# A change to a kernel

A Trainium2 kernel in raw Bass. Each change is traced through the code before it is run; then its result is given, and at the end why.

## The inputs

From the reference program:

~~~python
D_MODEL = 1024
BATCH = 1
SEQ = 1024
DEPTH = 1
DEC_BATCH = 1
DEC_SEQ = 32
PAST_LEN = 512
CHUNK = 64
D_PLE = 256
D_MIX = D_MODEL
D_A = D_MIX // 4
H_A = 4
GMLP_CHUNK = 128
D_B = D_MIX // 4
CONV_W = 3
D_C = D_MIX // 2
H_C = 4
DV_C = D_C // H_C
DK_C = DV_C // 2
GATE_RANK = 16
GATE_TAU = 16.0
D_FF = 2816
EPS = 1e-6
SPLIT_SIZES = (D_A, D_A, D_B, D_B, D_B, H_C * DK_C, H_C * DK_C, D_C, D_C, GATE_RANK)
P_TOT = sum(SPLIT_SIZES)
SPLIT_IDX = tuple(int(s) for s in np.cumsum(SPLIT_SIZES)[:-1])
kernel_name = "hybrid_streaming_gmlp_conv_gla_step"
_drawn_inputs = setup_inputs
def setup_inputs(seed: int = 0) -> dict:
    key = jax.random.key(seed)
    ks = jax.random.split(key, 32)
    def nrm(k, shape, scale=1.0):
        return jax.random.normal(k, shape, jnp.float32) * scale
    def gain(k, shape):
        return 1.0 + 0.05 * jax.random.normal(k, shape, jnp.float32)
    return {
        "x_prompt": nrm(ks[0], (BATCH, SEQ, D_MODEL)),
        "x_sample": nrm(ks[1], (DEC_BATCH, DEC_SEQ, D_MODEL)),
        "p_prompt": nrm(ks[2], (DEPTH, BATCH, SEQ, D_PLE)),
        "p_sample": nrm(ks[3], (DEPTH, DEC_BATCH, DEC_SEQ, D_PLE)),
        "state_conv": nrm(ks[4], (DEPTH, DEC_BATCH, CONV_W - 1, D_B)),
        "state_gla": nrm(ks[5], (DEPTH, DEC_BATCH, H_C, DK_C, DV_C), 0.5),
        "norm_ffn1": gain(ks[6], (DEPTH, D_MODEL)),
        "w_ffn1_gate": nrm(ks[7], (DEPTH, D_MODEL, D_FF), D_MODEL ** -0.5),
        "w_ffn1_up": nrm(ks[8], (DEPTH, D_MODEL, D_FF), D_MODEL ** -0.5),
        "w_ffn1_down": nrm(ks[9], (DEPTH, D_FF, D_MODEL), D_FF ** -0.5),
        "norm_mix": gain(ks[10], (DEPTH, D_MODEL)),
        "w_in": nrm(ks[11], (DEPTH, D_MODEL, P_TOT), D_MODEL ** -0.5),
        "w_s": nrm(ks[12], (DEPTH, H_A, GMLP_CHUNK, GMLP_CHUNK), GMLP_CHUNK ** -0.5),
        "b_s": 1.0 + 0.01 * jax.random.normal(ks[13], (DEPTH, H_A, GMLP_CHUNK), jnp.float32),
        "conv_w": nrm(ks[14], (DEPTH, CONV_W, D_B), CONV_W ** -0.5),
        "w_gate2": nrm(ks[15], (DEPTH, GATE_RANK, H_C * DK_C), GATE_RANK ** -0.5),
        "b_gate2": nrm(ks[16], (DEPTH, H_C * DK_C), 0.1),
        "gla_norm": gain(ks[17], (DEPTH, D_C)),
        "w_o": nrm(ks[18], (DEPTH, D_MIX, D_MODEL), D_MIX ** -0.5),
        "norm_ffn2": gain(ks[19], (DEPTH, D_MODEL)),
        "w_ffn2_gate": nrm(ks[20], (DEPTH, D_MODEL, D_FF), D_MODEL ** -0.5),
        "w_ffn2_up": nrm(ks[21], (DEPTH, D_MODEL, D_FF), D_MODEL ** -0.5),
        "w_ffn2_down": nrm(ks[22], (DEPTH, D_FF, D_MODEL), D_FF ** -0.5),
        "norm_ple": gain(ks[23], (DEPTH, D_MODEL)),
        "w_ple_gate": nrm(ks[24], (DEPTH, D_MODEL, D_MODEL), D_MODEL ** -0.5),
        "w_ple_proj": nrm(ks[25], (DEPTH, D_PLE, D_MODEL), D_PLE ** -0.5),
        "final_norm": gain(ks[26], (D_MODEL,)),
    }
def setup_inputs(seed=0):
    import zlib
    import numpy as np
    out = dict(_drawn_inputs(seed))
    spreads = {}
    factors = {'b_s': 8.0, 'gla_norm': 3.966, 'norm_ffn2': 3.879, 'norm_ple': 8.0}
    for name, (base, spread) in spreads.items():
        noise = np.random.default_rng([zlib.crc32(name.encode()), seed]).standard_normal(out[name].shape)
        drawn = base * np.exp(spread * noise) if base else spread * noise
        out[name] = __import__('jax').numpy.asarray(drawn.astype(out[name].dtype))
    for name, factor in factors.items():
        out[name] = (out[name] * factor).astype(out[name].dtype)
    return out
~~~

## The kernel

This version passes the check below. Parts that the changes do not touch are left out, as marked.

~~~python
from contextlib import ExitStack
import concourse.bass as bass
from concourse import mybir
P = 128
F32 = mybir.dt.float32
F32R = mybir.dt.float32r
ALU = mybir.AluOpType
ACT = mybir.ActivationFunctionType
def hybrid_trunk(nc, a, o):
    (y_prompt, y_sample, conv_prompt, gla_prompt, conv_sample, gla_sample, v_sample) = o
    depth, batch, seq, d_ple = a["p_prompt"].shape
    _, dec_batch, dec, d = a["x_sample"].shape[0:1] + a["x_sample"].shape[0:1] + a["x_sample"].shape[1:]
    assert depth == 1 and batch == 1 and dec_batch == 1
    ff = a["w_ffn1_gate"].shape[2]
    T = seq + dec
    KT = d // P
    FT = ff // P
    NB = 3
    TB = T // NB
    assert TB * NB == T and TB <= 512 and FT % 2 == 0
    NTILE = seq // P
    heads, dk, dv = a["state_gla"].shape[2:]
    L = 64
    NPAIR = heads // 2
# ... lines 25 to 29 left out
    assert dec <= L and 2 * dk == P and dv == P and d_a == 2 * P
    COL_U, COL_VA, COL_B, COL_C, COL_X, COL_Q, COL_K, COL_V, COL_R = 0, 2, 4, 6, 8, 10, 12, 14, 18
# ... lines 32 to 34 left out
    PAIRS = FT // 2
    KP = KT // 2
    HT, TQ = T // 2, T // 4
    assert FT % 2 == 0 and KT % 2 == 0 and TQ * 4 == T and 2 * TQ == HT
    NPROD = 7
    HI_AT = (1, 2, 4, 3, 5, 6, 7)
    LO_AT = (1, 2, 5, 3, 4, 6, 7)
    CHUNKS = [(0, 4), (4, 8), (8, PAIRS)]
    NQ = KT // 2
    UP_UNITS = 2 * PAIRS
# ... lines 45 to 69 left out
    g_wo = [take((SET_A, SET_B)[j % 2]) for j in range(KT)]
    u_wo = [take_unit(g) for g in g_wo]
    g_gate = [take(SET_A) for _ in range(KT)]
# ... lines 73 to 80 stand in the diff
    def xg_before(norm):
        return {1: 0, 3: KT}[norm]
    NROUND = 3
# ... lines 84 to 92 left out
    def made(u, idx, i=0):
# ... lines 94 to 111 left out
    for n, (idx, only) in enumerate(order):
# ... lines 113 to 129 left out
    with ctx:
# ... lines 131 to 140 left out
        ident = at("ident", [P, P])
# ... lines 142 to 144 left out
        eps = at("eps", [P, 1])
        ss = at("ss", [P, NTILE + 1])
        rcol = at("rcol", [P, NTILE + 1])
        ricol = at("ricol", [P, NTILE + 1])
# ... lines 149 to 169 left out
        hq = at("hq", [P, NPROD, HT], F32, x_at + KT // 2 * T * 4)
# ... lines 171 to 195 left out
        bias = at("bias", [P, NPAIR, P])
# ... lines 197 to 240 left out
        or_samples = at("or_samples", [P, heads, dec], F32, RING + 3 * T * 4)
        assert or_samples.manual_sbuf_range[1] <= a_t.manual_sbuf_range[1] and 3 * ZW <= 4 * T
        ps = ctx.enter_context(nc.psum_tensor("ps", [P, 8, 512], F32))
# ... lines 244 to 246 left out
        hop = nc.dram_tensor("h_ops", [PAIRS, P, NPROD, HT], F32).ap()
# ... lines 248 to 368 left out
        last_scaled = sem("last_scaled")
        last_added = sem("last_added")
        sq_summed = sem("sq_summed")
        sq_and_gain = sem("sq_and_gain")
        fin_mean = sem("fin_mean")
        fin_root = sem("fin_root")
# ... lines 375 to 378 left out
        outs = [sem(f"outs{i}") for i in range(4)]
        state_out = sem("state_out")
        block = ctx.enter_context(nc.Block())
        def banks(s):
            return ps[:, SETS[s]:SETS[s] + NB, 0:TB]
# ... lines 384 to 394 left out
        def x_block(k, t, m=None):
            cs = slice((t - 1) * HT, t * HT)
            if m is None:
                return x[:, k - 1:KT:2, cs]
            return x[:, 2 * m + k - 1, cs]
# ... lines 400 to 411 left out
        def last_of_chunk(u):
            n = u % UNITS
            return n == UP_UNITS - 1 or (n > UP_UNITS and (n - UP_UNITS) % NQ == NQ - 1 and n < UNITS - 1)
# ... lines 415 to 420 left out
        def over_token_tiles(eng, body):
# ... lines 422 to 426 left out
            body(NTILE // 2, 0, dec)
        r_sample = ps[:, SETS[SET_A], TB:TB + dec]
        r_sample_ffn = ps[:, 4, TB:TB + dec]
        def r_banks(norm):
            return 0 if norm == 0 else 6
        def r_sample_of(norm):
            if norm == 0:
                return ps[:, 2, TB:TB + dec]
            return {1: r_sample, 2: r_sample_ffn, 3: ps[:, 3, TB:TB + dec]}[norm]
        def x_tokens(t):
            if t == NTILE:
                return xin_s[0:dec, :]
# ... lines 439 to 450 left out
        def y_out(t):
            return wpst[:, t % 2, :] if t % 4 < 2 else wst[t % 2][:].rearrange("p a b -> p (a b)")
# ... lines 453 to 456 left out
        def x_ps(t):
            b = X_BANKS[t]
            if t == NTILE:
                return ps[:, b, 0:KT * dec].rearrange("p (j n) -> p j n", n=dec)
# ... lines 461 to 463 left out
        def rows_of(t):
            return slice(t * P, min(t * P + P, T))
# ... lines 466 to 475 left out
        def fin_bank(t):
            return (6, 0, 2, 6, 0, 2, 6, 0, 4)[t]
# ... lines 478 to 484 stand in the diff
            if t in FIN_BY_DVE:
                eng.wait_ge(fin_dve, FIN_BY_DVE.index(t) + 1)
# ... lines 487 to 497 stand in the diff
                ("gla_norm", heads), ("conv_w", 6), ("state_conv", 4), ("b_gate2", 2), ("final_norm", KT)]
        row_of, n_rows = {}, 0
# ... lines 500 to 519 left out
        def _(sp):
            def load(n, src, dst=None):
# ... lines 522 to 528 left out
                sp.dma_start(staged(n)[:] if dst is None else dst, src).then_inc(w_landed[b], 16)
            def column_tile(w, cs):
                return w[0, :, cs].rearrange("(k p) n -> p k n", p=P)
            def load_up(u, w, cs, i=0):
                if not (isinstance(i, int) and u + 2 * i < 2):
                    sp.wait_ge(wop_lo, nth(NPROD, u - 1, 0, i))
                sp.dma_start(wpair[u % 2][:], column_tile(w, cs)).then_inc(wp_landed[u % 2], 16)
            def load_down(u, wd):
# ... lines 537 to 539 left out
                sp.dma_start(wpair[u % 2][:, 0:2 * (p1 - p0)],
                             column_tile(wd[:, p0 * 2 * P:p1 * 2 * P], slice(q * 2 * P, q * 2 * P + 2 * P))
                             ).then_inc(wp_landed[u % 2], 16)
            def load_h(f, c, n0, n1):
                p0, p1 = CHUNKS[c]
                u = UNITS * f + UP_UNITS + NQ * c - 1
                sp.wait_ge(hop_out, 16 * (PAIRS * f + p1))
# ... lines 547 to 550 left out
            def store_h(f, i):
                sp.wait_ge(t_set, 4 * (PAIRS * f + 1) + 4 * i)
                sp.dma_start(hop[bass.ds(i, 1), :, :, :].rearrange("o p q n -> p (o q) n"), hq[:]
                             ).then_inc(hop_out, 16)
            def ffn(f, wg, wu, wd):
# ... lines 556 to 558 left out
                with sp.Fori(0, PAIRS - 1) as i:
                    cs = bass.ds(i * 2 * P + 2 * P, 2 * P)
                    load_up(u + 2, wg, cs, i)
                    load_up(u + 3, wu, cs, i)
# ... lines 563 to 568 left out
                store_h(f, PAIRS - 1)
                sp.wait_ge(hop_out, 16 * PAIRS * (f + 1))
# ... lines 571 to 588 left out
            def load_x(t):
                src = a["x_prompt"][0, t * P:t * P + P, :] if t < NTILE else a["x_sample"][0]
                sp.dma_start(x_tokens(t), src).then_inc(x_in[t], 16)
            def load_first(n):
                cs = slice((n - 1) * P, n * P)
                sp.dma_start(wpair[0][:, :, cs], column_tile(ffn_w1[0], cs)).then_inc(w0_landed[n - 1], 16)
# ... lines 595 to 602 left out
            load_up(1, ffn_w1[1], slice(0, 2 * P))
# ... lines 604 to 608 left out
            load(u_gl, column_tile(a["w_in"], slice(COL_GL, COL_GL + rank)),
                 dst=wst[u_gl % 2][:, :, 0:rank])
            tiles = [COL_VA, COL_VA + 1, COL_Q, COL_Q + 1, COL_K, COL_K + 1, COL_V, COL_V + 1,
                     COL_V + 2, COL_V + 3] + [COL_B + i for i in range(6)] + [COL_U, COL_U + 1] + \
                    [COL_R + i for i in range(heads)]
            for i, c in enumerate(tiles):
                load(u_va[0] + i, column_tile(a["w_in"], slice(c * P, c * P + P)))
                if i == 1:
# ... lines 617 to 623 left out
                    for h in range(heads):
                        sp.dma_start(bias[64 * (h % 2):64 * (h % 2) + 64, h // 2, :],
# ... lines 626 to 638 left out
            sp.dma_start(v_sample[0, 0], va_n[0:dec, :]).then_inc(state_out, 16)
# ... lines 640 to 645 left out
            for j in range(KT):
# ... lines 647 to 649 left out
                load(u_wo[j], column_tile(a["w_o"], slice(j * P, j * P + P)))
# ... lines 651 to 655 left out
                if j == 5:
                    load_up(UNITS, ffn_w2[0], slice(0, 2 * P))
            sp.wait_ge(full[g_wo[-1][0]], g_wo[-1][1] + 1)
            load_up(UNITS + 1, ffn_w2[1], slice(0, 2 * P))
# ... lines 660 to 663 left out
            for j in range(KT):
                load(u_ple[j], column_tile(a["w_ple_gate"], slice(j * P, j * P + P)))
                if j == 1:
# ... lines 667 to 669 left out
                    sp.dma_start(pnat[0:dec, NTILE, :], a["p_sample"][0, 0]).then_inc(p_in, 16)
                    sp.wait_ge(prod, made(2 * UNITS - 1, 4))
                    sp.dma_start(wpst[:], a["w_ple_proj"][0].rearrange("(k p) n -> p k n", p=P)
                                 ).then_inc(p_in, 16)
            for t in range(NTILE + 1):
                wait_evicted(sp, t)
# ... lines 676 to 682 stand in the diff
        @block.gpsimd
        def _(pool):
# ... lines 685 to 690 left out
            def w_sums(u, i=0):
                npair = pairs_of(u)
                m = slice(0, npair)
# ... lines 694 to 721 left out
            pool.memset(eps[:], EPS).then_inc(ones_set, 1)
            pool.memset(ident[:], 0.0).then_inc(ones_set, 1)
            pool.wait_ge(ones_set, 3)
            pool.affine_select(out=ident[:], in_=ident[:], compare_op=ALU.not_equal, fill=1.0, base=0,
# ... lines 726 to 730 left out
            pool.memset(reset[:].rearrange("p (b n) -> p b n", n=dec)[:, 0:T // dec:L // dec, 0:1], 0.0
# ... lines 732 to 808 left out
        def _(act):
# ... lines 810 to 821 left out
            def x_square(t):
                w = P if t < NTILE else dec
# ... lines 824 to 841 left out
            def first_norm_roots():
                act.wait_ge(x_sq, NTILE + 1)
                act.activation(rcol[:, 0:NTILE], ss[:, 0:NTILE], ACT.Sqrt, bias=eps[:], scale=1.0 / d)
                act.activation(rcol[0:dec, NTILE:NTILE + 1], ss[0:dec, NTILE:NTILE + 1], ACT.Sqrt,
                               bias=eps[0:dec], scale=1.0 / d).then_inc(rms_set, 1)
# ... lines 847 to 851 left out
            def norm_log(norm):
                act.wait_ge(r_full, norm + 1)
                act.activation(r[:, seq:T], r_sample_of(norm), ACT.Ln, bias=eps[:])
                act.activation(r[:, 0:seq].rearrange("p (b n) -> p b n", b=2),
                               ps[:, r_banks(norm):r_banks(norm) + 2, :], ACT.Ln, bias=eps[:]).then_inc(log_set, 1)
# ... lines 857 to 859 left out
            def w_op_hi(u, idx, i=0):
                npair = pairs_of(u)
                if idx in (0, 1, 6):
                    n, k = {0: (1, 1), 1: (1, 2), 6: (2, 2)}[idx]
                    wait_w_pair(act, u, n, i)
                    src = w_block(u, n, k, npair)
                else:
                    act.wait_ge(s_sum, nth(4, u, {3: 1, 2: 2, 4: 3, 5: 4}[idx], i))
                    src = wr_raw[idx][:, 0:npair]
                if u % UNITS > 0:
                    act.wait_ge(prod, made(u - 1, idx, i))
                act.activation(wr_hi[idx][:, 0:npair], src, ACT.Copy).then_inc(wop_hi, 1)
# ... lines 872 to 896 left out
            def first_sum(u, idx, dst, i=0):
                act.wait_ge(prod, made(u, idx, i))
                act.activation(two(dst), product_of(u, idx), ACT.Copy).then_inc(act_rd, 1)
            def silu(q):
                act.activation(sr[:, q, :], sr[:, q, :], ACT.Silu).then_inc(silu_set, 1)
            def h_part_hi(u, n):
                c = chunks_before(u)
                p0, p1 = chunk_of(u)
                f = u // UNITS
                act.wait_ge(hop_in[n], 16 * (c + 1))
                act.activation(x_op_hi(f, n)[:, 0:p1 - p0], x_op_raw(f, n)[:, KP - (p1 - p0):KP], ACT.Copy
                               ).then_inc(hop_hi, 1)
            def gate(f, it, i=0):
                u, k = UNITS * f + 2 * it, PAIRS * f + it
                act.wait_ge(h_set, 3 * (k - 1) + 1 + 3 * i)
                first_sum(u, 0, sr[:, 0, :], i)
# ... lines 913 to 915 left out
                first_sum(u, 2, sr[:, 1, :], i)
                act.wait_ge(g_set, gated(k, 1, i))
                silu(0)
                first_sum(u, 3, sr[:, 2, :], i)
# ... lines 920 to 928 left out
            def up(f, it, i=0, last=False):
                u, k = UNITS * f + 2 * it + 1, PAIRS * f + it
# ... lines 931 to 934 left out
                first_sum(u, 0, hq[:, 0, :], i)
                w_op_hi(u + 1, 0, i)
# ... lines 937 to 945 stand in the diff
                    h_part_hi(u + 1, 1)
                w_op_hi(u + 1, 2, i)
# ... lines 948 to 957 stand in the diff
                norm = 2 * f + 1
                before = w - (DOWN_UNITS - NQ)
                for idx in (0, 1, 3, 2, 4, 5, 6):
                    if first_of_chunk(u) and idx < 2:
# ... lines 962 to 972 stand in the diff
                        square(norm, 2 * (before - 1) + idx // 3)
                    if before == NQ - 1:
# ... lines 975 to 997 left out
            def ffn_rest(f):
                if f > 0:
                    up(f, 0)
                with act.Fori(0, PAIRS - 2) as i:
                    gate(f, 1, i)
                    up(f, 1, i)
                gate(f, PAIRS - 1)
                up(f, PAIRS - 1, last=True)
                for w in range(DOWN_UNITS):
                    down(f, w)
            def first_gate_end(f):
# ... lines 1009 to 1017 left out
                act.wait_ge(g_set, gated(PAIRS * f, 1))
                silu(0)
                w_op_hi(u + 1, 5)
                act.wait_ge(g_set, gated(PAIRS * f, 2))
                silu(2)
                w_op_hi(u + 1, 6)
                act.wait_ge(g_set, gated(PAIRS * f, 3))
# ... lines 1025 to 1070 left out
            first_sum(1, 0, hq[:, 0, :])
# ... lines 1072 to 1076 left out
            first_sum(1, 2, hq[:, 3, :])
# ... lines 1078 to 1083 left out
            first_sum(1, 3, hq[:, 5, :])
# ... lines 1085 to 1103 left out
            for c in range(NPAIR):
                s, use = g_z[c]
                act.wait_ge(full[s], use + 1)
                act.activation(mix[:, KE + c, :].rearrange("p (b n) -> p b n", b=NB), banks(s), ACT.Abs,
                               bias=cols[:, row_of["b_gate2"] + c:row_of["b_gate2"] + c + 1]
# ... lines 1109 to 1112 left out
                act.activation(mix[:, KE + c, :], mix[:, KE + c, :], ACT.Ln, bias=ones[:, 0:1]
# ... lines 1114 to 1126 left out
            def mixers(p, e, w=P):
# ... lines 1128 to 1148 left out
                act.activation(ln[0:w, 8:9], ln[0:w, 7:8], ACT.Sqrt, bias=eps[0:w]).then_inc(ln_root, 1)
# ... lines 1150 to 1163 left out
            def o_log(n):
                act.wait_ge(or_full, n + 1)
                if n == 0:
                    act.activation(or_samples[:].rearrange("p h n -> p (h n)"), ps[:, 6, 0:heads * dec], ACT.Ln,
                                   bias=eps[:]).then_inc(o_log_set, 1)
# ... lines 1169 to 1171 left out
                act.activation(or_tile[n % 2].rearrange("p (b n) -> p b n", b=2), ps[:, 6:8, :], ACT.Ln,
                               bias=eps[:]).then_inc(o_log_set, 1)
# ... lines 1174 to 1268 left out
            first_sum(UNITS, 0, sr[:, 0, :])
# ... lines 1270 to 1273 left out
            first_sum(UNITS, 2, sr[:, 1, :])
            first_sum(UNITS, 3, sr[:, 2, :])
# ... lines 1276 to 1280 left out
            def final_square(j):
                act.wait_ge(x_added, j + 1)
                if j == 0:
                    act.wait_ge(p_lo, NROUND)
                if j > 1:
                    act.wait_ge(sq_summed, j - 1)
                act.activation(fin_acc[:] if j == 0 else fin_sq[:], x[:, j, :], ACT.Square, scale=float(d) ** -0.5)
                act.activation(x[:, j, :], x[:, j, :], ACT.Copy, scale=final_gain(j)).then_inc(sq_and_gain, 1)
            for j in range(KT):
# ... lines 1290 to 1296 left out
                    norm_scale(3)
                elif j < KT - 1:
# ... lines 1299 to 1311 stand in the diff
                    act.wait_ge(ple_set, KT - 1)
                act.wait_ge(last_scaled, blk + 1)
                act.activation(sg[:, cs], tg[:, cs], ACT.Sigmoid).then_inc(gate_sig, 1)
# ... lines 1315 to 1320 left out
            def y_rows(t):
                rs = fin_row(t)
                act.wait_ge(fin_full, t + 1)
# ... lines 1324 to 1330 stand in the diff
                    act.activation(y_out(t)[rs, d // 2:d], ps[rs, fin_bank(t) + 1, :], ACT.Copy,
                                   scale=ricol[rs, t:t + 1]).then_inc(fin_act, 1)
            def y_root(blk):
                tiles = FIN_TILES[blk]
                act.wait_ge(fin_mean, blk + 1)
# ... lines 1336 to 1353 stand in the diff
            def split_lo(n, width=P):
                b = n % 2
# ... lines 1356 to 1371 left out
            def first_norm_inverse():
                dve.wait_ge(rms_set, 1)
                dve.reciprocal(ricol[:, 0:NTILE], rcol[:, 0:NTILE])
                dve.reciprocal(ricol[0:dec, NTILE:NTILE + 1], rcol[0:dec, NTILE:NTILE + 1]
# ... lines 1376 to 1382 left out
            def w_op_lo(u, idx, i=0):
                npair = pairs_of(u)
                m = slice(0, npair)
                dve.wait_ge(wop_hi, nth(NPROD, u, HI_AT[idx], i))
                if idx in (0, 1, 6):
                    n, k = {0: (1, 1), 1: (1, 2), 6: (2, 2)}[idx]
                    src = w_block(u, n, k, npair)
                else:
                    if idx in (2, 3):
                        dve.wait_ge(s_sum, nth(4, u, 4 if idx == 2 else 2, i))
                    src = wr_raw[idx][:, m]
                dve.tensor_tensor(wr_lo[idx][:, m], src, wr_hi[idx][:, m].bitcast(F32), ALU.subtract
                                  ).then_inc(wop_lo, 1)
            def w_sum(u, n, i=0):
                npair = pairs_of(u)
                m = slice(0, npair)
# ... lines 1399 to 1485 left out
            def h_product(u, k, n, slot, q, i=0):
                dve.wait_ge(dve_rd, drained(u, n, i))
                dve.wait_ge(sr_set, 4 * k + n + 4 * i)
                dve.tensor_tensor(hq[:, slot, :], hq[:, slot, :], sr[:, q, :], ALU.mult).then_inc(h_set, 1)
            def h_part_lo(u, n):
# ... lines 1491 to 1493 left out
                low = slice(KP - (p1 - p0), KP)
# ... lines 1495 to 1497 left out
            def gate(f, it, i=0):
                u, v, k = UNITS * f + 2 * it, UP_UNITS * f + 2 * it, PAIRS * f + it
# ... lines 1500 to 1519 left out
            def up(f, it, i=0, own_sums=True):
                u, v, k = UNITS * f + 2 * it + 1, UP_UNITS * f + 2 * it + 1, PAIRS * f + it
                w_op_lo(u + 1, 0, i)
                silu_scaled(k, 3, 1, i)
                second_sum(u, v, 1, hq[:, 0, :], i)
                h_product(u, k, 1, 0, 0, i)
# ... lines 1526 to 1531 left out
                second_sum(u, v, 4, hq[:, 5, :], i)
                if own_sums:
                    w_sum(u + 1, 3, i)
                h_product(u, k, 2, 5, 2, i)
                w_op_lo(u + 1, 4, i)
                second_sum(u, v, 5, hq[:, 3, :], i)
                if own_sums:
                    w_sum(u + 1, 4, i)
                h_product(u, k, 3, 3, 1, i)
# ... lines 1541 to 1546 left out
            def h_sums(k, i=0):
                dve.wait_ge(h_set, 3 * k + 3 + 3 * i)
                dve.tensor_tensor(hq[:, 4, :], hq[:, 5, :], hq[:, 3, :], ALU.subtract).then_inc(t_set, 1)
                dve.wait_ge(t_set, 4 * k + 1 + 4 * i)
                dve.tensor_tensor(hq[:, 2, :], hq[:, 4, :], hq[:, 0, :], ALU.add).then_inc(t_set, 1)
                dve.tensor_tensor(hq[:, 3, :], hq[:, 3, :], hq[:, 0, :], ALU.subtract).then_inc(t_set, 1)
            def h_last(u, k, i=0):
                dve.wait_ge(prod, made(u, 6, i))
                dve.wait_ge(sr_set, 4 * k + 4 + 4 * i)
                dve.tensor_tensor(two(hq[:, 1, :]), product_of(u, 6), two(sr[:, 3, :]), ALU.mult
                                  ).then_inc(dve_rd, 1)
            def h_last_sum(u, k, i=0):
                dve.wait_ge(dve_rd, drained(u, 4, i))
                dve.wait_ge(t_set, 4 * k + 2 + 4 * i)
                dve.tensor_tensor(hq[:, 6, :], hq[:, 1, :], hq[:, 2, :], ALU.subtract).then_inc(t_set, 1)
            def last_up(f):
                u, v, k = UNITS * f + UP_UNITS - 1, UP_UNITS * (f + 1) - 1, PAIRS * (f + 1) - 1
                w_op_lo(u + 1, 0)
                silu_scaled(k, 3, 1)
                second_sum(u, v, 1, hq[:, 0, :])
                h_product(u, k, 1, 0, 0)
                w_op_lo(u + 1, 1)
                silu_scaled(k, 4, 3)
                h_part_lo(u + 1, 0)
                w_sum(u + 1, 1)
                w_sum(u + 1, 2)
# ... lines 1573 to 1584 stand in the diff
                w_op_lo(u + 1, 6)
                h_part_lo(u + 1, 2)
            def add_product(u, idx):
# ... lines 1588 to 1638 left out
            def down(f, w):
# ... lines 1640 to 1646 left out
                    return down_after_change(u)
                if last_of_chunk(u):
                    return down_before_change(u)
# ... lines 1650 to 1655 stand in the diff
                        if idx == 3:
                            w_sum(u + 1, 1)
                            w_sum(u + 1, 2)
# ... lines 1659 to 1688 left out
            def first_gate_end(f):
                u, v, k = UNITS * f, UP_UNITS * f, PAIRS * f
# ... lines 1691 to 1707 left out
            def ffn_rest(f):
                if f > 0:
                    up(f, 0, own_sums=False)
                with dve.Fori(0, PAIRS - 2) as i:
                    gate(f, 1, i)
                    up(f, 1, i)
                gate(f, PAIRS - 1)
# ... lines 1715 to 1780 left out
            second_sum(1, 1, 1, hq[:, 0, :])
# ... lines 1782 to 1790 left out
            second_sum(1, 1, 4, hq[:, 5, :])
# ... lines 1792 to 1797 left out
            h_product(1, 0, 1, 0, 0)
            w_sum(2, 3)
            w_op_lo(2, 4)
            second_sum(1, 1, 5, hq[:, 3, :])
# ... lines 1802 to 1804 left out
            h_product(1, 0, 2, 5, 2)
            silu_scaled(0, 3, 1)
            h_product(1, 0, 3, 3, 1)
# ... lines 1808 to 1818 left out
            def keep(use, slot):
                src = result(use)
                dve.tensor_tensor(blocks(mix[:, slot, :]), src, blocks(r[:]), ALU.mult
# ... lines 1822 to 1829 left out
            rows_ = slice(2 * GLW, 3 * GLW)
# ... lines 1831 to 1833 left out
            rows_ = slice(GLW, 2 * GLW)
# ... lines 1835 to 1861 left out
            for c in range(NPAIR):
                dve.wait_ge(e_r, 2 * c + 1)
                src = result(g_qkv[c])
# ... lines 1865 to 1868 left out
            for c in range(NPAIR):
                dve.wait_ge(e_r, 2 * c + 2)
                s, use = g_qkv[2 + c]
                src = result(g_qkv[2 + c])
# ... lines 1873 to 1888 left out
            def mixers(p, e, w=P):
# ... lines 1890 to 1913 left out
                dve.reciprocal(ln[0:w, 9:10], ln[0:w, 8:9]).then_inc(ln_inv, 1)
# ... lines 1915 to 1941 left out
                dve.tensor_tensor(mix[:, VA:VA + 2, bass.ds(t * P, w)],
                                  ps[:, 3, 0:2 * P].rearrange("p (c n) -> p c n", c=2)[:, :, 0:w],
                                  bias[:, :, 0:w], ALU.add).then_inc(gm_set, 1)
# ... lines 1945 to 1960 left out
            def scale_r(h):
                src = result(g_r[h])
# ... lines 1963 to 1966 left out
                dve.tensor_tensor(blocks(r_gate[:]), src, blocks(r[:]), ALU.mult
# ... lines 1968 to 2016 left out
            for j in range(KT):
# ... lines 2018 to 2036 left out
                src = result(g_wo[j])
                dve.tensor_tensor(blocks(x[:, j, :]), src, blocks(x[:, j, :]), ALU.add
# ... lines 2039 to 2069 left out
            def p_lo_round(g):
                w = min(4 * P, T - 4 * P * g)
                cs = slice(4 * P * g, 4 * P * g + w)
                dve.wait_ge(p_hi, g + 1)
                dve.tensor_tensor(hp_lo[:, :, cs], p_ps(g)[:, :, 0:w], hp_hi[:, :, cs].bitcast(F32), ALU.subtract
                                  ).then_inc(p_lo, 1)
            def wp_part_lo(n, cs):
                dve.wait_ge(wp_hi, n + 1)
                dve.tensor_tensor(wpl[:, :, cs], wpst[:, :, cs], wph[:, :, cs].bitcast(F32), ALU.subtract
                                  ).then_inc(wp_lo, 1)
            def final_square_added(j):
                dve.wait_ge(sq_and_gain, j + 1)
                if j > 1:
                    dve.wait_ge(sq_summed, j - 1)
                dve.tensor_tensor(fin_acc[:], fin_acc[:], fin_sq[:], ALU.add).then_inc(sq_summed, 1)
            for j in range(KT):
                if j == 0:
# ... lines 2087 to 2089 left out
                    wp_part_lo(0, slice(0, P))
                    split_lo(u_ple[1])
                    dve.wait_ge(r_set, 4)
                elif j < KT - 1:
# ... lines 2094 to 2099 stand in the diff
                dve.tensor_tensor(blocks(tg[:]), src, blocks(r[:]), ALU.mult).then_inc(free[SET_A], 1)
                if j == 0:
                    wp_part_lo(1, slice(P, d))
                src = result(g_proj[j])
                dve.wait_ge(gate_sig, j + 1)
# ... lines 2105 to 2112 stand in the diff
                if blk == 0:
                    dve.wait_ge(gate_sig, KT - 1)
                dve.tensor_tensor(tg[:, cs], ps[:, 2 * blk, 0:cs.stop - cs.start], r[:, cs], ALU.mult
                                  ).then_inc(last_scaled, 1)
            def last_tile_added(blk):
                cs = LAST[blk]
# ... lines 2119 to 2122 left out
                dve.tensor_tensor(h32[:, cs], ps[:, 2 * blk + 1, 0:cs.stop - cs.start], sg[:, cs], ALU.mult
                                  ).then_inc(ple_set, 1)
                dve.wait_ge(ple_set, KT + blk)
                dve.tensor_tensor(x[:, KT - 1, cs], x[:, KT - 1, cs], h32[:, cs], ALU.add
                                  ).then_inc(last_added, 1)
                dve.wait_ge(last_added, 2 * blk + 1)
                dve.tensor_scalar(h32[:, cs], x[:, KT - 1, cs], final_gain(KT - 1), None, ALU.mult
                                  ).then_inc(last_added, 1)
            def last_square_added(blk):
                cs = LAST[blk]
                dve.wait_ge(sq_and_gain, KT + blk)
                dve.tensor_tensor(fin_acc[:, cs], fin_acc[:, cs], fin_sq[:, cs], ALU.add).then_inc(sq_summed, 1)
            def y_inverse(blk):
                tiles = FIN_TILES[blk]
                cs = slice(tiles[0], tiles[-1] + 1)
                dve.wait_ge(fin_root, blk + 1)
                dve.reciprocal(ricol[:, cs], rcol[:, cs]).then_inc(fin_inv, 1)
            def y_rows(t):
                rs = fin_row(t)
                dve.wait_ge(fin_full, t + 1)
# ... lines 2143 to 2149 stand in the diff
                    dve.tensor_scalar(y_out(t)[rs, 0:d // 2], ps[rs, fin_bank(t), :],
                                      ricol[rs, t:t + 1], None, ALU.mult).then_inc(fin_dve, 1)
            last_gate_scaled(0)
            last_tile_added(0)
            final_square_added(KT - 2)
            last_square_added(0)
            last_gate_scaled(1)
# ... lines 2157 to 2170 stand in the diff
                if use > 0:
                    pe.wait_ge(free[s], released[s][use - 1])
                else:
# ... lines 2174 to 2181 left out
            def project(n, s, ready=None, hooks={}, norm=1, tell_used=False):
                pe.wait_ge(w_lo, n + 1)
                b = n % 2
                for k in range(KT):
                    if ready is not None:
                        pe.wait_ge(ready[0], ready[1] + k + 1)
                    last = three_passes(lambda blk: ps[:, SETS[s] + blk, 0:TB], wh[b][:, k, :], wl[b][:, k, :],
                                        xh_of(norm, k), xl_of(norm, k), range(NB), k == 0, k == KT - 1)
# ... lines 2190 to 2200 left out
            def across(out, inv, c):
                w = out.shape[1]
                return pe.matmul(out, inv[0:w, c:c + 1].broadcast_to([w, P]), ident[0:w, 0:w],
# ... lines 2204 to 2208 left out
            def first_norm_spread():
                pe.wait_ge(inv_set, 1)
                across(r_sample_of(0), ricol, NTILE)
                for t in range(NTILE):
                    last = across(ps[:, r_banks(0) + t // 4, t % 4 * P:t % 4 * P + P], ricol, t)
# ... lines 2214 to 2325 left out
            def ffn(f):
# ... lines 2327 to 2333 left out
                with pe.Fori(0, PAIRS - 2) as i:
# ... lines 2335 to 2340 left out
            def x_tile(t):
# ... lines 2342 to 2347 left out
                w = P if t < NTILE else dec
                src = x_tokens(t)
                for j in range(KT):
                    last = pe.transpose(x_ps(t)[:, j, 0:w], src[:, j * P:j * P + P], ident[0:w, 0:w])
                last.then_inc(xt_full, 1)
            def rows_as_columns(n):
# ... lines 2354 to 2356 left out
                pe.transpose(ps[:, 7 if n == KT else 3, 0:n], rows[0:n, :], ident[0:n, 0:n]).then_inc(rows_t, 1)
# ... lines 2358 to 2367 left out
            def project_rank(n, s):
                pe.wait_ge(w_lo, n + 1)
                for k in range(KT):
                    pe.wait_ge(xg_lo, xg_before(1) + k + 1)
                    for x_ in (xh, xl):
                        for blk in range(NB):
# ... lines 2374 to 2383 left out
            def gate_z(c):
# ... lines 2385 to 2388 left out
                for blk in range(NB):
# ... lines 2390 to 2395 left out
            for h in range(heads):
                last = pe.transpose(ps[:, 6, h * P:h * P + P], ws_in[:, h, :], ident[:])
# ... lines 2398 to 2402 left out
            def mixers(p, e, w=P):
# ... lines 2404 to 2431 left out
                for c in range(2):
                    pe.transpose(ps[0:w, 4, c * P:c * P + P], stat[:, KE + c, :], ident[:])
                for c in range(2):
                    pe.transpose(ps[0:w, 4, 2 * P + c * P:3 * P + c * P], stat[:, VA + c, :], ident[:])
                for h in range(heads):
                    if first and h == heads - 1:
                        pe.wait_ge(free[SET_A], released[SET_A][g_qkv[7][1]])
                    last = pe.transpose(ps[0:w, 3, h * P:h * P + P], stat[:, V_ + h, :], ident[:])
# ... lines 2440 to 2446 left out
                def beside(ks):
                    for k in ks:
                        last = three_passes(lambda blk: ps[:, blk, 0:TB], wh[b][:, k, :], wl[b][:, k, :],
                                            xh[:, k, :], xl[:, k, :], range(NB), k == 0, k == KT - 1)
# ... lines 2451 to 2489 left out
            def o_means(n):
                pe.wait_ge(osq_set, n + 1)
                if n == 0:
                    pe.wait_ge(o_set, NTILE + 1)
                    last = pe.matmul(ps[:, 6, 0:heads * dec], ones[:], or_samples[:].rearrange("p h n -> p (h n)"),
# ... lines 2495 to 2510 left out
            def p_round(g):
# ... lines 2512 to 2517 left out
                for t in range(4 * g, min(4 * g + 4, NTILE + 1)):
                    w = P if t < NTILE else dec
                    for c in range(2):
                        last = pe.transpose(p_ps(g)[:, c, t % 4 * P:t % 4 * P + w],
                                            pnat[0:w, t, c * P:c * P + P], ident[0:w, 0:w])
# ... lines 2523 to 2529 left out
            for j in range(KT - 1):
# ... lines 2531 to 2544 left out
                ple_proj(j, range(NB), lambda blk: SETS[SET_B] + blk).then_inc(full[SET_B], 1)
            def out_tile(t):
# ... lines 2547 to 2549 left out
                if t == 0:
                    pe.wait_ge(sq_and_gain, KT - 1)
# ... lines 2552 to 2558 stand in the diff
                    pe.wait_ge(sq_summed, KT - 2 + blk + 1)
# ... lines 2560 to 2566 stand in the diff
                last.then_inc(fin_mean, 1)
            def last_passes(blk, bank, w_hi_, w_lo_, x_hi_, x_lo_, start, stop):
                cs = LAST[blk]
                for w_, x_ in ((w_hi_, x_hi_), (w_hi_, x_lo_), (w_lo_, x_hi_)):
                    last = pe.matmul(ps[:, bank, 0:cs.stop - cs.start], w_, x_[:, cs],
                                     start=start and w_ is w_hi_ and x_ is x_hi_, stop=stop and w_ is w_lo_)
                return last
            wait_free(*g_gate[KT - 1])
            n = u_ple[KT - 1]
            pe.wait_ge(w_lo, n + 1)
# ... lines 2577 to 2582 stand in the diff
                                       xh_of(3, k), xl_of(3, k), k == 0, k == KT - 1)
                last.then_inc(last_gate, 1)
# ... lines 2585 to 2591 stand in the diff
                last.then_inc(last_proj, 1)
                if blk == 1:
# ... lines 2594 to 2601 stand in the diff
            for t in FIN_TILES[2]:
                if t == NTILE:
                    pe.wait_ge(fin_root, NB)
# ... lines 2605 to 2610 left out
def kernel(**inputs):
# ... lines 2612 to 2622 left out
    _, batch, dec, _ = inputs["p_sample"].shape
# ... lines 2624 to 2626 left out
    shapes = [(1, seq, d), (batch, dec, d), (depth, 1, taps - 1, d_b), (depth, 1, heads, dk, dv),
              (depth, batch, taps - 1, d_b), (depth, batch, heads, dk, dv), (depth, batch, dec, d_a)]
    outs = [nc.dram_tensor(f"out_{i}", s, F32, kind="ExternalOutput").ap() for i, s in enumerate(shapes)]
    hybrid_trunk(nc, ins, outs)
    got = _run(nc, [arrays], core_ids=[0])
    return tuple(got.results[0][f"out_{i}"] for i in range(len(shapes)))
~~~

## The check

Each version is built for the chip and then run in the instruction-level simulator with its race detector on. The run must end, and the outputs must be finite and agree with the reference within bounds. A version can fail by a data race, a semaphore race, a deadlock, NaN or inf, wrong values, a read of memory that it has not written, or a refusal by the build. The simulator fills memory that was never written with NaN and refuses most reads of bytes that still belong to an earlier tile. The race detector takes semaphore waits and drains, with what follows from them, as order. Queue order serves between TensorE's matmuls and transposes, except in the row-tile case below; on another engine it does not order a compute instruction's write after an earlier compute instruction's read, whatever the distance. It also counts as data races, when nothing orders them, two engines on one PSUM bank and 32-partition quadrant, reads included; two matmuls from different row tiles of one tiling mode into one bank and quadrant; and two Pool instructions in which different Q7 cores both read or both write the same 16 partitions, the cores being counted from each operand's start partition. A wait on an engine's compute instruction covers its earlier compute instructions. Most reads of SBUF or PSUM bytes last written under another tensor's name are refused, padding included.

## Change 1, to the kernel above

~~~diff
--- before.py
+++ after.py
@@ -73,8 +73,8 @@
     g_proj = [take(SET_B, counted=False) for _ in range(KT)]
     LAST = [slice(0, 3 * P), slice(3 * P, 6 * P), slice(6 * P, T)]
     FIN_TILES = [range(0, 3), range(3, 6), range(6, NTILE + 1)]
-    FIN_BY_ACT = [0, 1, 3, 5, 7, NTILE]
-    FIN_BY_DVE = [2, 4, 6, NTILE]
+    FIN_BY_ACT = [0, 1] + list(range(3, NTILE + 1))
+    FIN_BY_DVE = list(range(2, NTILE + 1))
     u_ple = [take_unit(g) for g in g_gate]
     HALF_TILES = -(-HT // P)
     BY_ACT = [1, 3, 5, 7]
@@ -478,7 +478,7 @@
         def fin_ps(t):
             return ps[:, fin_bank(t):fin_bank(t) + 2, :]
         def fin_means(tiles):
-            return ps[:, 4 if tiles[0] in FIN_TILES[1] else 5, 500 + tiles[0]:500 + tiles[-1] + 1]
+            return ps[:, 5, 500 + tiles[0]:500 + tiles[-1] + 1]
         def wait_evicted(eng, t):
             if t in FIN_BY_ACT:
                 eng.wait_ge(fin_act, FIN_BY_ACT.index(t) + 1)
@@ -487,11 +487,9 @@
         def blk_of(t):
             return min(t // 3, NB - 1)
         def fin_columns(t):
-            if t < NTILE:
-                return slice(t * P, t * P + P)
-            return slice(T - P, T)
+            return slice(t * P, min(t * P + P, T))
         def fin_row(t):
-            return slice(0, P) if t < NTILE else slice(P - dec, P)
+            return slice(0, P) if t < NTILE else slice(0, dec)
         def blocks(t):
             return t.rearrange("p (b n) -> p b n", b=NB)
         ROWS = [("norm_ffn1", KT), ("norm_mix", KT), ("norm_ffn2", KT), ("norm_ple", KT),
@@ -676,7 +674,7 @@
                 if t < NTILE:
                     sp.dma_start(y_prompt[0, t * P:t * P + P, :], y_out(t)).then_inc(outs[t % 4], 16)
                 else:
-                    sp.dma_start(y_sample[0], y_out(t)[P - dec:P]).then_inc(outs[t % 4], 16)
+                    sp.dma_start(y_sample[0], y_out(t)[0:dec]).then_inc(outs[t % 4], 16)
             for b in range(4):
                 sp.wait_ge(outs[b], 16 * len(range(b, NTILE + 1, 4)))
             sp.wait_ge(state_out, 16 * N_STATE_OUT)
@@ -937,9 +935,9 @@
                 act.wait_ge(dve_rd, drained(u - 1, 4, i))
                 silu(3)
                 w_op_hi(u + 1, 1, i)
-                first_sum(u, 2, hq[:, 3, :], i)
                 if last:
                     h_part_hi(u + 1, 0)
+                first_sum(u, 2, hq[:, 3, :], i)
                 first_sum(u, 3, hq[:, 5, :], i)
                 w_op_hi(u + 1, 3, i)
                 if last:
@@ -948,10 +946,10 @@
                 w_op_hi(u + 1, 4, i)
                 if last:
                     h_part_hi(u + 1, 2)
-                    h_part_hi(u + 1, 3)
                 w_op_hi(u + 1, 5, i)
                 w_op_hi(u + 1, 6, i)
                 if last:
+                    h_part_hi(u + 1, 3)
                     h_part_hi(u + 1, 4)
             def down(f, w):
                 u = UNITS * f + UP_UNITS + w
@@ -962,11 +960,10 @@
                         h_part_hi(u, 5 + idx)
                     if last_of_chunk(u) and idx in (3, 2, 5):
                         h_part_hi(u + 1, {3: 0, 2: 1, 5: 2}[idx])
-                    if last_of_chunk(u) and idx == 5:
-                        h_part_hi(u + 1, 3)
                     if w < DOWN_UNITS - 1:
                         w_op_hi(u + 1, idx)
                     if last_of_chunk(u) and idx == 6:
+                        h_part_hi(u + 1, 3)
                         h_part_hi(u + 1, 4)
                     if 0 < before < NQ - 1 and idx in (1, 3):
                         act.wait_ge(dve_rd, drained(u, 0))
@@ -1299,13 +1296,13 @@
                     split_hi(u_ple[j + 1])
                 if j == 0:
                     act.activation(wph[:, :, P:d], wpst[:, :, P:d], ACT.Copy).then_inc(wp_hi, 1)
+                if 0 < j < KT - 1:
+                    final_square(j - 1)
                 if j < KT - 1:
                     act.wait_ge(free[SET_A], released[SET_A][g_gate[j][1]])
                     if j > 0:
                         act.wait_ge(ple_set, j)
                     act.activation(sg[:], tg[:], ACT.Sigmoid).then_inc(gate_sig, 1)
-                if j > 0:
-                    final_square(j - 1)
             def last_sigmoid(blk):
                 cs = LAST[blk]
                 if blk == 0:
@@ -1324,7 +1321,7 @@
                 act.wait_ge(fin_inv, blk_of(t) + 1)
                 if t > 3:
                     act.wait_ge(outs[t % 4], 16 * (t // 4))
-                if t < NTILE:
+                if t < FIN_BY_DVE[0]:
                     act.activation(y_out(t)[rs].rearrange("p (b n) -> p b n", b=2), fin_ps(t)[rs], ACT.Copy,
                                    scale=ricol[rs, t:t + 1]).then_inc(fin_act, 1)
                 else:
@@ -1336,18 +1333,20 @@
                 act.activation(rcol[:, tiles[0]:tiles[-1] + 1], fin_means(tiles), ACT.Sqrt, bias=eps[:]
                                ).then_inc(fin_root, 1)
             last_sigmoid(0)
+            final_square(KT - 2)
             last_square(0)
             last_sigmoid(1)
             last_square(1)
             y_root(0)
             y_rows(0)
             y_rows(1)
+            y_root(1)
             last_sigmoid(2)
-            y_root(1)
+            y_rows(3)
             last_square(2)
-            y_rows(3)
+            y_rows(4)
             y_root(2)
-            for t in (5, 7, NTILE):
+            for t in range(5, NTILE + 1):
                 y_rows(t)
         @block.vector
         def _(dve):
@@ -1573,12 +1572,10 @@
                 w_op_lo(u + 1, 3)
                 second_sum(u, v, 4, hq[:, 5, :])
                 w_sum(u + 1, 3)
-                h_product(u, k, 2, 5, 2)
                 h_part_lo(u + 1, 1)
                 w_op_lo(u + 1, 4)
                 second_sum(u, v, 5, hq[:, 3, :])
                 w_sum(u + 1, 4)
-                h_product(u, k, 3, 3, 1)
                 w_op_lo(u + 1, 2)
                 w_op_lo(u + 1, 5)
                 h_last(u, k)
@@ -1650,6 +1647,8 @@
                 for idx in range(NPROD):
                     add_product(u, idx)
                     if w == 1 and idx == 0:
+                        h_product(u - 2, PAIRS * (f + 1) - 1, 2, 5, 2)
+                        h_product(u - 2, PAIRS * (f + 1) - 1, 3, 3, 1)
                         h_sums(PAIRS * (f + 1) - 1)
                         h_last_sum(u - 2, PAIRS * (f + 1) - 1)
                     if not last:
@@ -2094,6 +2093,8 @@
                     split_lo(u_ple[j + 1])
                 if j == KT - 1:
                     continue
+                if j > 1:
+                    final_square_added(j - 1)
                 src = result(g_gate[j])
                 if j > 0:
                     dve.wait_ge(gate_sig, j)
@@ -2105,8 +2106,6 @@
                 if j > 0:
                     dve.wait_ge(x_added, j)
                 dve.tensor_tensor(blocks(h32[:]), src, blocks(sg[:]), ALU.mult).then_inc(ple_set, 1)
-                if j > 1:
-                    final_square_added(j - 1)
             def last_gate_scaled(blk):
                 cs = LAST[blk]
                 dve.wait_ge(last_gate, blk + 1)
@@ -2143,7 +2142,7 @@
                 dve.wait_ge(fin_inv, blk_of(t) + 1)
                 if t > 3:
                     dve.wait_ge(outs[t % 4], 16 * (t // 4))
-                if t < NTILE:
+                if t not in FIN_BY_ACT:
                     dve.tensor_scalar(y_out(t)[rs].rearrange("p (b n) -> p b n", b=2), fin_ps(t)[rs],
                                       ricol[rs, t:t + 1], None, ALU.mult).then_inc(fin_dve, 1)
                 else:
@@ -2157,14 +2156,16 @@
             last_tile_added(1)
             last_square_added(1)
             y_inverse(0)
+            y_inverse(1)
             y_rows(2)
             last_gate_scaled(2)
             last_tile_added(2)
-            y_inverse(1)
+            y_rows(3)
             y_rows(4)
+            y_rows(5)
             y_inverse(2)
-            y_rows(6)
-            y_rows(NTILE)
+            for t in FIN_TILES[2]:
+                y_rows(t)
         @block.tensor
         def _(pe):
             def wait_free(s, use):
@@ -2552,7 +2553,7 @@
                 pe.wait_ge(last_added, 2 * blk_of(t) + 2)
                 for j in range(KT):
                     src = x[:, j, fin_columns(t)] if j < KT - 1 else h32[:, fin_columns(t)]
-                    last = pe.transpose(fin_ps(t)[:, j // 4, j % 4 * P:j % 4 * P + P], src, ident[:])
+                    last = pe.transpose(fin_ps(t)[fin_row(t), j // 4, j % 4 * P:j % 4 * P + P], src, ident[:])
                 last.then_inc(fin_full, 1)
             def mean_squares(blk):
                 if blk < NB - 1:
@@ -2560,7 +2561,7 @@
                 else:
                     pe.wait_ge(sq_and_gain, KT + blk)
                 for t in FIN_TILES[blk]:
-                    out = fin_means([t])
+                    out = fin_means([t])[fin_row(t)]
                     last = pe.matmul(out, fin_acc[:, fin_columns(t)], ones[:, 0:1], start=True, stop=blk < NB - 1)
                     if blk == NB - 1:
                         last = pe.matmul(out, fin_sq[:, fin_columns(t)], ones[:, 0:1], start=False, stop=True)
@@ -2577,6 +2578,7 @@
             for blk in range(NB):
                 for k in range(KT):
                     if blk == NB - 1 and k == KT // 2:
+                        mean_squares(1)
                         pe.wait_ge(ple_set, KT + 1)
                         out_tile(2)
                     last = last_passes(blk, 2 * blk, wh[n % 2][:, k, :], wl[n % 2][:, k, :],
@@ -2585,7 +2587,7 @@
                 if blk == 0:
                     pe.wait_ge(ple_set, KT - 1)
                 if blk == NB - 1:
-                    pe.wait_ge(fin_root, 1)
+                    pe.wait_ge(fin_root, 2)
                 for c in range(2):
                     last = last_passes(blk, 2 * blk + 1, wph[:, c, d - P:d], wpl[:, c, d - P:d],
                                        hp_hi[:, c, :], hp_lo[:, c, :], c == 0, c == 1)
@@ -2594,8 +2596,6 @@
                     mean_squares(0)
                     out_tile(0)
                     out_tile(1)
-            pe.wait_ge(last_scaled, NB)
-            mean_squares(1)
             for t in FIN_TILES[1]:
                 out_tile(t)
             mean_squares(2)
~~~

### Trace

**1. The diff, in order.**
- Lists: `FIN_BY_ACT` becomes 0, 1, 3..8 and `FIN_BY_DVE` becomes 2..8.
- `fin_means`: all tiles now use PSUM bank 5. Tiles 3..5 used bank 4.
- `fin_columns`/`fin_row`: tile 8 becomes columns 1024:1056 and partitions 0:32.
- SP: `y_sample` is stored from `y_out(t)[0:dec]`.
- ACT FFN: `h_part_hi` calls move, in `up` and `down`.
- ACT tail: `final_square` goes ahead of the sigmoid. `final_square(6)` follows `last_sigmoid(0)`. The `y_root`/`y_rows` calls are reordered.
- ACT and DVE `y_rows`: new tests choose a whole or a half tile.
- DVE: two `h_product` calls move from `last_up` to `down`, w == 1. `final_square_added` moves up. The tail is reordered.
- PE: transposes and means go to `fin_row(t)`. `mean_squares(1)` moves into block 2 at k == 4. The `fin_root` wait goes from 1 to 2, and the `last_scaled` wait for NB is removed.

**2. Eviction lists.** ACT calls tiles 0, 1, 3, 4, 5..8, which is list order. DVE calls 2, 3, 4, 5, 6, 7, 8, also list order. Tile 2 is not in `FIN_BY_ACT`, so DVE moves both of its banks. From tile 3 on, DVE takes `fin_bank(t)` and ACT takes `fin_bank(t) + 1`, which are different banks. Each `index(t) + 1` therefore names the right increment.

**3. Moved FFN products.** For w == 1, u - 2 is `UNITS*f + UP_UNITS - 1`, the last up unit, and k is `PAIRS*(f+1) - 1`. That matches the removed calls. `h_sums` follows and waits for `h_set` at 3k + 3, which the two calls now supply just before it. `h_part_hi` keeps its order 0, 1, 2, 3, 4, so `hop_hi` counts the same parts. Whether `x_op_raw` shares bytes with `sr` or `hq` is in left-out lines.

**4. Does moving the squares close a cycle?** At j = 1 ACT runs `final_square(0)`, needing `x_added` 1, which follows DVE's `ple_set` 1 of trip 0. At j = 3 ACT runs `final_square(2)`, needing `sq_summed` 1. DVE gives that at its j = 2 trip from `final_square_added(1)`, which needs `sq_and_gain` 2 from ACT's j = 2 trip. At j = 6 `final_square(5)` needs `sq_summed` 4, from DVE's j = 5 trip. After the loop, `final_square(6)` needs `sq_summed` 5, from DVE's j = 6 trip, and it raises `sq_and_gain` to 7 for `final_square_added(6)`. It stands behind `last_sigmoid(0)`, which needs only `last_scaled` 1, and DVE issues that before its add. The chain always moves forward.

**5. Tail for deadlock.** `mean_squares(1)` waits for `sq_summed` at KT - 2 + 2 = 8. DVE has six adds from `final_square_added(1..6)`, then `last_square_added(0)` and `(1)`: eight, all before `y_inverse(0)`. PE's wait for `fin_root` 2 needs ACT's `y_root(1)`, behind `y_rows(0)` and `y_rows(1)`. Those need `out_tile(0)` and `out_tile(1)`, issued earlier by PE, and `y_inverse(0)`. ACT's `y_rows(3)` before `last_square(2)` needs `out_tile(3)`, which PE issues before `mean_squares(2)`. No cycle appears on the printed lines.

**6. Who else is in bank 5 when `mean_squares(1)` writes it?** PE at the end of block 1 runs `mean_squares(0)`, writing `ps[:, 5, 500..502]`, and increments `fin_mean` to 1. ACT then runs `y_root(0)`: wait `fin_mean` 1, read `fin_means(tiles)` = `ps[:, 5, 500:503]`, increment `fin_root` to 1.
PE meanwhile issues `out_tile(0)`, `out_tile(1)`, block 2's gate passes k = 0..3 into bank 4, then `mean_squares(1)`, which writes `ps[:, 5, 503..505]` over all four quadrants.
The columns differ, but the bank and quadrants are the same. The Trainium skill's page on PSUM says a TensorE write and a ScalarE read in one bank and quadrant collide even at disjoint columns.

**7. Does a wait order that write after the ACT read?** The wait inside is `sq_summed` 8. Its last increment comes from `last_square_added(1)`, waiting for `sq_and_gain` at KT + 1 = 9, which is ACT's `last_square(1)`. ACT's queue is `last_square(1)`, `y_root(0)`, `y_rows(0)`. So the chain reaches only an instruction ahead of `y_root(0)`, never `y_root(0)` itself. DVE's add also precedes `y_inverse(0)`, so nothing comes through `fin_root` that way.
`pe.wait_ge(fin_root, 2)` comes later, before block 2's projection. `pe.wait_ge(ple_set, KT + 1)` stands after `mean_squares(1)` and counts DVE products. `out_tile(0)` and `out_tile(1)` print waits on `sq_and_gain` KT - 1 and `last_added` 2. Three lines at the head of `out_tile` are left out, so a wait there is unseen. In the old code tiles 3..5 used bank 4 and PE had waited for `fin_root` 1 before reaching them. Both protections are gone for this pair, and the two accesses stay unordered.

**8. Tile 8's root.** `mean_squares(2)` now writes column 508 of bank 5 only on partitions 0:32. `y_root(2)` still reads `ps[:, 5, 506:509]` on 128 partitions, then `y_inverse(2)` takes all of `ricol[:, 6:9]`. Partitions 32..127 of column 508 hold an older value, or none. A signed leftover gives Sqrt of a negative, hence NaN; an unwritten word is a bad read. `y_rows(8)` uses only rows 0:32, so the output itself would stay clean. Which earlier stage last wrote that column is left out. This is a second real fault, met after step 6's pair.

**9. Tile 8's rows.** Transposing 32 columns of x gives 32 rows. The output `fin_ps(8)[0:32]`, eviction rows 0:32 and store `[0:dec]` agree. Its banks 4 and 5 are taken after `pe.wait_ge(fin_root, NB)`, so the mean columns have been read by then.

**10. Weighing.** The counts and the tail order hold up. The moved `mean_squares(1)` and its new bank leave a TensorE write beside ScalarE's `y_root(0)` read in bank 5, in every quadrant, with no semaphore path on the printed lines. That pair comes before the partial read of step 8, which would be NaN or an unwritten read. The forecast is a data race on PSUM bank 5.

Verdict before the run: it fails with a data race (chance of passing: 5 in 100).

### Result

The version failed with a data race.

~~~text
PsumBankConflict: PSUM bank conflict (core 0): PE WRITE(ps) and the earlier Activation READ(ps) both use PSUM bank 5, partitions 0-31, and nothing orders them: the earlier instruction is Activation instruction #1019 and engine PE is only synchronized with Activation instructions through #1018.
Prior Instruction I-2443 : ACT Activation wait:S[fin_mean]>=1 out=[dt.float32@rcol_55_set:[[9, 128], [1, 3]]] in=[dt.float32@ps_set+3060:[[4096, 128], [1, 3]], dt.float32@eps_53_set:[[1, 128], [1, 1]], 1, 0] func=ActivationFunctionType.Sqrt  update:S[fin_root]++1
Current Instruction I-15004 :  PE Matmult wait:S[sq_summed]>=8 out=[dt.float32@ps_set+3063:[[4096, 128], [1, 1]]] in=[dt.float32@ones_50_set:[[128, 128], [1, 1]], dt.float32@fin_acc_156_set+384:[[1056, 128], [1, 128]]] start_tensor_calc=True stop_tensor_calc=True tile_size=(128, 128) tile_position=(0, 0) 
~~~

## Trying a fix

Step 6 found this pair, step 7 its missing order: #1019 is `y_root(0)` reading from +3060, the PE write at +3063 is `mean_squares(1)`, and PE reaches only #1018. A `fin_root` wait supplies order. Step 8's partial column is mended in `y_root` and `y_inverse`.

~~~diff
--- before.py
+++ after.py
@@ -1331,6 +1331,10 @@
                 tiles = FIN_TILES[blk]
                 act.wait_ge(fin_mean, blk + 1)
-                act.activation(rcol[:, tiles[0]:tiles[-1] + 1], fin_means(tiles), ACT.Sqrt, bias=eps[:]
-                               ).then_inc(fin_root, 1)
+                whole = [t for t in tiles if t < NTILE]
+                last = act.activation(rcol[:, whole[0]:whole[-1] + 1], fin_means(whole), ACT.Sqrt, bias=eps[:])
+                if NTILE in tiles:
+                    last = act.activation(rcol[0:dec, NTILE:NTILE + 1], fin_means([NTILE])[0:dec], ACT.Sqrt,
+                                          bias=eps[0:dec])
+                last.then_inc(fin_root, 1)
             last_sigmoid(0)
             final_square(KT - 2)
@@ -2134,7 +2138,10 @@
             def y_inverse(blk):
                 tiles = FIN_TILES[blk]
-                cs = slice(tiles[0], tiles[-1] + 1)
+                cs = slice(tiles[0], min(tiles[-1] + 1, NTILE))
                 dve.wait_ge(fin_root, blk + 1)
-                dve.reciprocal(ricol[:, cs], rcol[:, cs]).then_inc(fin_inv, 1)
+                last = dve.reciprocal(ricol[:, cs], rcol[:, cs])
+                if NTILE in tiles:
+                    last = dve.reciprocal(ricol[0:dec, NTILE:NTILE + 1], rcol[0:dec, NTILE:NTILE + 1])
+                last.then_inc(fin_inv, 1)
             def y_rows(t):
                 rs = fin_row(t)
@@ -2579,4 +2586,5 @@
                 for k in range(KT):
                     if blk == NB - 1 and k == KT // 2:
+                        pe.wait_ge(fin_root, 1)
                         mean_squares(1)
                         pe.wait_ge(ple_set, KT + 1)
~~~

`fin_root` 1 comes from `y_root(0)`, whose `fin_mean` 1 PE has already supplied, so the wait orders the bank 5 write and closes no cycle. Each split still increments once, on its last instruction, and tile 8 reads only the 32 rows it wrote. Left-out waits around the reordered tail, such as those of `last_square` and `out_tile`, could still hide another race. A pass is likely. Chance of passing: 80 in 100.

The patched version passed the check.

The run confirms that the `fin_root` wait removes the reported race and closes no cycle; the patched version was not run on a chip. The patch cures the fault. The `fin_root` wait gives up only the overlap of `mean_squares(1)`, and what PE issues after it, with `y_root(0)`. The hunks in `y_root` and `y_inverse` were not tested alone, so the run does not show that step 8's column needed mending.

## Why change 1 failed

The deciding rule is that two engines on one PSUM bank and quadrant must be ordered, even at different columns. The check states it, and the skill page on PSUM agrees. By that page, a chip would raise `PSUM_COLLISION` and could return wrong read data if the two overlapped. Whether they overlap depends on timing and was not run.

Before the change, `pe.wait_ge(fin_root, 1)` preceded `mean_squares(1)`, and tiles 3 to 5 used bank 4.

The trace in hindsight. The forecast before the first run was right. Steps 6 and 7 decided it.

Step 4 says that `last_sigmoid(0)` "needs only `last_scaled` 1". It also has `act.wait_ge(ple_set, KT - 1)`, that is 7, which DVE's trip 6 supplies, so no cycle follows.

Step 4 also rested on the unprinted producer of `x_added`, and it left out that `final_square(0)`, now ahead of trip 1's sigmoid, waits for `p_lo` at `NROUND` too; the calls that raise `p_lo` are not printed. Step 3 left byte sharing open.

The result settles step 7's doubt about the hidden lines in `out_tile`: no wait there covered the read.

Step 8 calls the 128-partition read of column 508 "a second real fault", and step 10 says that it "would be NaN or an unwritten read". The printed lines do not show either: a non-negative leftover would give a finite root in rows that are never stored. The failing run stopped before that read, and the patched version no longer has it, because it handles tile 8 on `[0:dec]` in `y_root` and `y_inverse`. What that column held is not printed.

To carry over. When a PSUM access, read or write, is moved earlier or into another bank, follow its waits back to the exact instruction they cover on each other engine that uses that bank and quadrant, and check that this reaches that engine's last earlier access there, read or write, even where the columns differ.
